# A change to a kernel

A Trainium2 kernel in raw Bass. Each change is traced through the code before it is run; then its result is given, and at the end why.

## The inputs

From the reference program:

~~~python
D_MODEL = 2048
BATCH = 1
SEQ = 512
DEPTH = 1
D_MIX = D_MODEL
WIDTH_A = D_MIX // 2
WIDTH_B = D_MIX - WIDTH_A
CHUNK = 128
HEADS_A = 8
DH_A = WIDTH_A // HEADS_A
HEADS_B = 16
DH_B = WIDTH_B // HEADS_B
Q_BLOCK = 128
EPS = 1e-6
SPLIT_SIZES = (WIDTH_A, WIDTH_A, WIDTH_A, WIDTH_B, WIDTH_B, WIDTH_B, WIDTH_B, HEADS_B)
D_IN = sum(SPLIT_SIZES)
DEPTH_2 = 2
GRID_W = 64
CTX_LEN = 256
GLA_HEADS = 4
GLA_DK = 256
GLA_DV = 256
GLA_KEY_W = GLA_HEADS * GLA_DK
GLA_VAL_W = GLA_HEADS * GLA_DV
GLA_GATE_RANK = 16
GLA_TAU = 16.0
GLA_CHUNK = 64
CONV_W = D_MODEL // 2
CONV_K = 3
POOL_W = D_MODEL
POOL_WINDOWS = (2, 4, 8, 16)
POOL_GROUP = POOL_W // len(POOL_WINDOWS)
E_SIZES = (GLA_KEY_W, GLA_VAL_W, GLA_GATE_RANK, GLA_GATE_RANK, GLA_KEY_W, GLA_VAL_W,
           CONV_W, CONV_W, CONV_W, CONV_W)
E_IN = sum(E_SIZES)
E_STATE_COLS = GLA_KEY_W + GLA_VAL_W + 2 * GLA_GATE_RANK
E_MIX = GLA_VAL_W + CONV_W
O_IN = 2 * POOL_W
LN_EPS = 1e-5
_drawn_inputs = setup_inputs
def setup_inputs(seed=0):
    out = dict(first_inputs(seed))
    for name, value in second_inputs(seed + 1).items():
        if name != "x":
            out[name + "_2"] = value
    return out
def setup_inputs(seed=0):
    import zlib
    import numpy as np
    out = dict(_drawn_inputs(seed))
    spreads = {}
    factors = {'b_ada': 4.917,
     'ln_v_b': 8.0,
     'ctx_2': 8.0,
     'c_ctx_2': 8.0,
     'b_ada_2': 6.424,
     'w_gate_f_2': 8.0,
     'b_gate_f_2': 8.0,
     'w_gate_b_2': 8.0,
     'b_gate_b_2': 8.0,
     'gla_norm_w_2': 47.913,
     'pool_scale_2': 46.305}
    for name, (base, spread) in spreads.items():
        noise = np.random.default_rng([zlib.crc32(name.encode()), seed]).standard_normal(out[name].shape)
        drawn = base * np.exp(spread * noise) if base else spread * noise
        out[name] = jnp.asarray(drawn.astype(out[name].dtype))
    for name, factor in factors.items():
        out[name] = (out[name] * factor).astype(out[name].dtype)
    return out
~~~

## The kernel

This version passes the check below. Parts that the changes do not touch are left out, as marked.

~~~python
import numpy as np
import concourse.bass as bass
from concourse import mybir
P = 128
D = 2048
S = 512
SC = 256
KT = D // P
GC = 512
NT = S // P
NTC = SC // P
EPS, LN_EPS = 1e-6, 1e-5
ALPHA = float(np.float32(4.0 ** 0.25))
TAU = 16.0
HEADS_A, HEADS_B, DH_B = 8, 16, 64
# ... lines 16 to 22 left out
def plan():
    g = []
    def add(name, w, col, n, mode, operand, kt=KT, tile0=0, tok=S, width=GC):
        for i in range(n):
            g.append(dict(name=name, i=i, n=n, w=w, col=col + GC * i, width=width, mode=mode,
                          operand=operand, kt=kt, tile0=tile0 + 4 * i if kt < KT else 0, tok=tok, part=None))
# ... lines 29 to 67 left out
GROUPS, FIRST, CHUNKS = plan()
DVE_EVAC = ("wo1", "wo2", "wo3", "xp", "pool")
N_START = 8
VEC = {}
# ... lines 72 to 74 left out
    VEC[_n] = _at
# ... lines 76 to 84 left out
def early(n):
    if n and GROUPS[n - 1]["operand"] == GROUPS[n]["operand"] or GROUPS[n]["name"] == "cr":
        return 0
    return min(GROUPS[n]["kt"], KT - 4)
def attention_first(k):
    return FIRST[("ua", "ga")[k]]
def level_tiles(n):
    return T_HEAD + sum(T_LEVEL[:n + 1]) if n >= 0 else T_HEAD + n + 1
N_CONST = 7 * P + S
TMP = 0
# ... lines 95 to 101 stand in the diff
    2048, 2560, 3072, 7168, 8192, 9216, 10240, 11264, 13312, 15360, 15872)
AT_CONV, CONV_SLOTS = 3072, 7
AT_ROWS, AT_GATE = 2048, 4352
AT_OUT = 8704
ARENA = 17408
class Build:
    def __init__(self, nc, A, out):
# ... lines 109 to 114 left out
        self.Y = sb("Y", [P, KT, S])
# ... lines 116 to 122 left out
        self.vec = sb("vec", [P, NVEC])
        self.mod = sb("mod", [P, 144 + 32])
        self.bf = sb("bf", [P, 1])
        self.small = sb("small", [P, 96])
        self.arena = sb("arena", [P, ARENA])
        self.ps = nc.alloc_psum_tensor("ps", [P, 8, GC], f32)
        c = self.const
        self.ident, self.ones = c[:, 0:P], c[:, P:2 * P]
# ... lines 131 to 137 left out
        self.c_sp = nc.dram_tensor("conv_spill", (P, 2 * GLA_HEADS, 4 * S), f32, kind="Internal").ap()
        self.sems = {}
        self.bank_free = [self.sem("even_banks_free"), self.sem("odd_banks_free")]
# ... lines 141 to 143 left out
    def at(self, word, *shape):
        n = 1
        for k in shape:
            n *= k
        assert word + n <= ARENA, (word, shape)
        v = self.arena[:, word:word + n]
        if len(shape) == 2:
            v = v.rearrange("p (a b) -> p a b", a=shape[0])
        if len(shape) == 3:
            v = v.rearrange("p (a b c) -> p a b c", a=shape[0], b=shape[1])
        return v
    def sem(self, name):
        if name not in self.sems:
            self.sems[name] = self.nc.alloc_semaphore(name)
        return self.sems[name]
# ... lines 159 to 170 left out
def sync_program(B, sp):
    A, sem, at = B.A, B.sem, B.at
    rows = B.Y[:, 15, :].rearrange("p (r c) -> p r c", c=P)
    loads = 0
    def vector(name, src):
        nonlocal loads
        k, n = VEC[name], src.shape[0]
        while n:
            r, q = divmod(k, P)
            m = min(n, P - q)
            sp.dma_start(rows[q:q + m, r, :], src[0:m, :]).then_inc(sem("rows_in"), 16)
# ... lines 182 to 184 left out
    cut = lambda a: a.rearrange("(k p) -> k p", p=P)
# ... lines 186 to 202 left out
    for n in range(64):
        pair, kt = divmod(n, KT)
        if n >= 8:
            sp.wait_ge(sem("acc_step"), start_step(n - 8))
        sp.dma_start(ring[:, n % 8, :], w_ada[:, kt, pair * 1024:(pair + 1) * 1024]).then_inc(B.start_in[n % 8], 16)
        if n == 7:
            sp.dma_start(at(AT_X_TOK, NT, D), A["x"][0].rearrange("(n p) d -> p n d", p=P)).then_inc(sem("x_in"), 16)
# ... lines 210 to 214 left out
    sp.dma_start(B.x_sp, B.Y[:, :, :]).then_inc(sem("spilled"), 16)
    def spill_stream(m):
        sp.wait_ge(sem("scaled"), 4 * (m + 1))
        sp.dma_start(B.x_sp, B.Y[:, :, :]).then_inc(sem("spilled"), 16)
# ... lines 219 to 226 left out
    def modulation(n, m):
# ... lines 228 to 235 left out
        sp.dma_start(B.a_raw[:, m % 2, :, :], src[:, 2 * m:2 * m + 2, c:c + GC]).then_inc(B.a_in[m % 2], 16)
    def stream(n, middle=None):
        pairs = GROUPS[n]["kt"] // 2
        before = n and GROUPS[n - 1]["part"] is not None
# ... lines 240 to 256 left out
    def residual(n):
        i = GROUPS[n]["i"]
        if i == 0:
            if GROUPS[n]["name"] == "wo2":
                sp.wait_ge(sem("conv_done"), 8)
            sp.wait_ge(sem("spilled"), 16 * (1 + ("wo1", "wo2", "wo3").index(GROUPS[n]["name"])))
            sp.wait_ge(B.bank_free[(n - 1) % 2], (n - 1) // 2 + 1)
        else:
            sp.wait_ge(B.bank_free[(n - 1) % 2], (n - 1) // 2 + 1)
        sp.dma_start(at(AT_XRES, 4, S), B.x_sp[:, 4 * i:4 * i + 4, :]).then_inc(sem("residual_in"), 16)
    def attention_turn(r, k):
# ... lines 268 to 273 left out
        for m in range(KT // 2):
            slot = (g["kc"] // 2 + m) % RAW
            sp.wait_ge(sem("lo_done"), r * 16 + (g["kc"] + 2 * m - 2 * RAW + 2))
            sp.dma_start(B.w_raw[:, slot, :, :],
                         B.weight(g)[:, 2 * m:2 * m + 2, bass.ds(r * GC + g["col"], GC)]).then_inc(B.w_in[slot], 16)
# ... lines 279 to 282 left out
    def state_stores():
# ... lines 284 to 291 left out
    def beside_store(k, i):
        sp.wait_ge(sem("beside_left"), i * 8 + (4 * k + 8))
        rows = B.c_sp[:, 2 * i + k, :] if isinstance(i, int) else \
            B.c_sp[:, bass.ds(i * 2 + k, 1), :].rearrange("p o w -> p (o w)")
        sp.dma_start(rows, B.a_raw[:, :, :, :].rearrange("p a b c -> p (a b c)")).then_inc(sem("beside_stored"), 16)
    def head_turn(i):
        g = GROUPS[FIRST["beside"]]
        for m in range(KT):
            slot = (g["kc"] // 2 + m) % RAW
            sp.wait_ge(sem("lo_done"), i * 32 + (g["kc"] + 2 * m - 2 * RAW + 2))
            col = g["col"] + m // 8 * GC
            cols = slice(col, col + GC) if isinstance(i, int) else bass.ds(i * 2 * GC + col, GC)
            sp.dma_start(B.w_raw[:, slot, :, :], B.weight(g)[:, 2 * (m % 8):2 * (m % 8) + 2, cols])\
# ... lines 305 to 313 stand in the diff
    def state_in():
        sp.wait_ge(sem("states_spilled"), 16)
        sp.wait_ge(sem("gates_cleared"), 2)
        head_loads(0)
    def conv_loads(i, m):
# ... lines 319 to 323 left out
        if 0 <= j < 8:
            if j >= CONV_SLOTS:
                sp.wait_ge(sem("conv_done"), j - CONV_SLOTS + 1)
# ... lines 327 to 334 stand in the diff
                 A["b_s"].rearrange("o h t -> o (h t)").to_broadcast([P, HEADS_A * P])).then_inc(sem("bs_in"), 16)
    names = [x["name"] for x in GROUPS]
    for n, name in enumerate(names):
# ... lines 338 to 344 left out
        if name in ("ua", "ga"):
            if g["i"] == 0:
                with sp.Fori(0, 2) as r:
# ... lines 348 to 353 stand in the diff
                sp.dma_start(at(TMP, 2, 1024)[:, r, :], A[v].to_broadcast([P, 1024])).then_inc(sem("ln_rows_in"), 16)
        if name == "q" and g["i"] == 0:
# ... lines 356 to 358 left out
            for b in range(NT):
                sp.dma_start(at(AT_FQ, NT, HEADS_B)[:, b, :],
# ... lines 361 to 371 left out
    for k in range(2):
        sp.wait_ge(sem(f"out_done_{k}"), 16 * NT // 2)
# ... lines 374 to 379 left out
def start_step(n):
    pair, kt = divmod(n, KT)
    return 34 * pair + 2 + 2 * (kt + 1)
def pool_program(B, pool):
    nc, sem, at = B.nc, B.sem, B.at
    n = FIRST["wo1"]
    pool.wait_ge(B.bank_free[n % 2], n // 2 + 1)
# ... lines 387 to 390 left out
    nc.gpsimd.memset(B.small[0:1, 95:96], 0.0).then_inc(sem("gates_cleared"), 1)
# ... lines 392 to 396 left out
    nc.gpsimd.memset(B.small[0:1, 95:96], 0.0).then_inc(sem("gates_cleared"), 1)
def scalar_program(B, act):
    nc, sem, at, ps, Y = B.nc, B.sem, B.at, B.ps, B.Y
    ACT = mybir.ActivationFunctionType
    f32 = mybir.dt.float32
    Act = nc.scalar.activation
    def high_tile(c, width):
        raw, fill = c // 2 % RAW, c // (2 * RAW)
        if c % 2 == 0:
            act.wait_ge(B.w_in[raw], 16 * (fill + 1))
        if c >= RING:
            act.wait_ge(sem("w_used"), c - RING + 1)
        Act(B.w_hi[:, c % RING, 0:width], B.w_raw[:, raw, c % 2, 0:width], ACT.Copy).then_inc(sem("hi_done"), 1)
    def step(n, t):
        c, k, width = GROUPS[n]["kc"], GROUPS[n]["kt"], GROUPS[n]["width"]
        after = GROUPS[n + 1]["width"] if n + 1 < len(GROUPS) else 0
# ... lines 413 to 416 left out
    def ahead(n):
        c, k, width = GROUPS[n]["kc"], GROUPS[n]["kt"], GROUPS[n]["width"]
        after = GROUPS[n + 1]["width"] if n + 1 < len(GROUPS) else 0
        if k == KT and after == width and not early(n):
            with act.Fori(0, 2) as r:
                for t in range(c + 4, c + 12):
# ... lines 423 to 426 left out
                    Act(B.w_hi[:, t % RING, 0:width], B.w_raw[:, raw, t % 2, 0:width],
                        ACT.Copy).then_inc(sem("hi_done"), 1)
# ... lines 429 to 439 left out
    def split_hi(operand, src, tok=S, tiles=KT, ready=None):
        if operand:
            last = max(x["kc"] + x["kt"] for x in GROUPS if x["operand"] == operand - 1)
            act.wait_ge(sem("w_used"), last)
        for t in range(tiles):
# ... lines 445 to 452 stand in the diff
    def from_y(operand, first=0, tiles=KT):
# ... lines 454 to 460 stand in the diff
                act.wait_ge(sem("centred"), 4 * (m - 2) + j + 1)
            elif m == 1:
                n = FIRST["wo1"] + j
                act.wait_ge(B.bank_free[n % 2], n // 2 + 1)
            if m == 0:
                act.wait_ge(sem("x_turned"), 4 * j + 4)
            k = 4 * m + j
            if j >= 2:
                act.wait_ge(sem("squares_summed"), k - 1)
# ... lines 470 to 487 stand in the diff
    Act(B.vec[:, 0:48], B.vec[:, 0:48], ACT.Silu).then_inc(sem("vec_ready"), 1)
# ... lines 489 to 498 stand in the diff
            if i == 0:
                gla_scalar(B, act)
# ... lines 501 to 510 left out
        free = B.bank_free[n % 2]
        if name not in DVE_EVAC:
            act.wait_ge(sem("w_used"), g["kc"] + g["kt"])
# ... lines 514 to 522 stand in the diff
            act.wait_ge(sem("bf_in"), 16)
            Act(f, ps[96:112, bank, :], ACT.Identity, bias=B.bf[96:112, :]).then_inc(free, 1)
            nc.scalar.drain()
            Act(f2, f, ACT.Abs)
            nc.scalar.drain()
# ... lines 528 to 533 stand in the diff
            Act(at(AT_K, 8, S)[:, 4 * i:4 * i + 4, :], banks, ACT.Copy).then_inc(free, 1)
        if name == "v":
# ... lines 536 to 542 stand in the diff
            Act(at(TMP, 4, S), banks, ACT.Silu).then_inc(sem("tmp_full"), 1)
            nc.scalar.drain().then_inc(free, 1)
        if name == "gb" and i == 1:
            act.wait_ge(sem("mixer_out"), 1)
            from_y(1)
        if name == "wo1" and i == 3:
            from_mod(2, SC)
        if name == "cr":
            Act(B.arena[0:32, AT_RC:AT_RC + SC], ps[0:32, bank, 0:SC], ACT.Copy).then_inc(free, 1)
            norm(1)
        if name == "ck":
            Act(at(AT_KC, NTC, 1024)[:, :, i * GC:(i + 1) * GC], ps[:, bank:bank + 2, :], ACT.Copy).then_inc(free, 1)
        if name == "cv":
            Act(at(AT_VC, NTC, 1024)[:, :, i * GC:(i + 1) * GC], ps[:, bank:bank + 2, :], ACT.Copy).then_inc(free, 1)
# ... lines 557 to 559 left out
        if name == "r":
            act.wait_ge(sem("gates_cleared"), 2)
            Act(B.arena[0:32, AT_RT:AT_RT + S], ps[0:32, bank, :], ACT.Copy).then_inc(free, 1)
        if name == "ek":
            Act(Y[:, 4 * i:4 * i + 4, :], banks, ACT.Copy).then_inc(free, 1)
        if name == "eq":
            Act(Y[:, 8 + 4 * i:12 + 4 * i, :], banks, ACT.Copy, scale=DK ** -0.5).then_inc(free, 1)
        if name == "ev":
            Act(at(AT_VE, NT, 1024)[:, :, i * GC:(i + 1) * GC], banks, ACT.Copy).then_inc(free, 1)
# ... lines 569 to 571 left out
                act.wait_ge(sem("pooled"), 4)
                from_y(6)
        if name == "egb" and i == 1:
# ... lines 575 to 582 stand in the diff
    norm(3)
    for t in range(NT):
        for j in range(4):
# ... lines 586 to 589 left out
            Act(at(AT_OUT, 2, D)[:, t % 2, j * GC:(j + 1) * GC], ps[:, k % 4, :], ACT.Copy).then_inc(sem("out_taken"), 1)
# ... lines 591 to 595 left out
def attention_scalar(B, act, k):
    nc, sem, at, ps, Y = B.nc, B.sem, B.at, B.ps, B.Y
    ACT = mybir.ActivationFunctionType
    Act = nc.scalar.activation
# ... lines 600 to 604 left out
    with act.Fori(0, 2) as i:
        made = 4
        def high_to(tiles):
            nonlocal made
            while made < tiles:
# ... lines 610 to 613 left out
                Act(B.w_hi[:, c % RING, :], B.w_raw[:, c // 2 % RAW, c % 2, :], ACT.Copy).then_inc(sem("hi_done"), 1)
# ... lines 615 to 617 left out
        Act(at(AT_QST, 2, S), Y[:, bass.ds(i * 2 + (4 * k + 8), 2), :], ACT.Copy).then_inc(sem("staged"), 1)
        Act(at(AT_KST, 2, S), at(AT_K, 8, S)[:, bass.ds(i * 2 + 4 * k, 2), :], ACT.Copy).then_inc(sem("staged"), 1)
        for u in range(17):
            if u < 16:
                w = P * (u % 4 + 1)
                act.wait_ge(sem("logits"), i * 16 + (32 * k + u + 9))
                Act(logit[:, u % 2, 0:w], logit[:, u % 2, 0:w], ACT.Exp, bias=B.small[:, 8 + u % 2:9 + u % 2],
                    accum_out=B.small[:, 16 + u:17 + u]).then_inc(sem("probs"), 1)
            if u == 11:
                pair_out(B, act, i, k, 0)
            if u >= 1:
                w = P * ((u - 1) % 4 + 1)
                act.wait_ge(sem("p_turned"), i * 16 + (32 * k + u + 2))
                act.wait_ge(sem("pv"), i * 16 + (32 * k + u))
# ... lines 632 to 643 stand in the diff
    act.wait_ge(B.sem("o_turned"), i * 2 + (4 * k + q + 3))
    act.sem_inc(B.sem("scalar_passed"), 1)
    B.nc.scalar.activation(B.Y[:, bass.ds(i * 2 + (4 * k + q + 8), 1), :], B.ps[:, 6:7, :],
                           mybir.ActivationFunctionType.Copy).then_inc(B.sem("o_taken"), 1)
def context_scalar(B, act):
    nc, sem, at, ps = B.nc, B.sem, B.at, B.ps
    ACT = mybir.ActivationFunctionType
    Act = nc.scalar.activation
    tc = at(AT_TC, 8, GC)
# ... lines 653 to 655 left out
    Act(tc, tc, ACT.Exp, scale=-1.0)
    nc.scalar.drain()
    Act(tc, tc, ACT.Ln, bias=1.0).then_inc(sem("ctx_log"), 1)
    act.wait_ge(sem("ctx_sums"), 1)
    act.wait_ge(sem("ctx_gates"), 1)
    Act(tc, ps[:, :, :], ACT.Exp, scale=1.0 / TAU).then_inc(sem("ctx_decays"), 1)
    act.wait_ge(sem("ctx_states"), 1)
    Act(at(AT_STO, 8, GC), ps[:, :, :], ACT.Copy).then_inc(sem("states_out"), 1)
def gla_scalar(B, act):
    nc, sem, at, ps, Y = B.nc, B.sem, B.at, B.ps, B.Y
    ACT = mybir.ActivationFunctionType
    Act = nc.scalar.activation
# ... lines 668 to 676 left out
    with act.Fori(0, GLA_HEADS) as i:
        made = 4
        def high_to(tiles):
            nonlocal made
            while made < tiles:
# ... lines 682 to 685 left out
                Act(B.w_hi[:, c % RING, :], B.w_raw[:, c // 2 % RAW, c % 2, :], ACT.Copy).then_inc(sem("hi_done"), 1)
                made += 1
        def leave(k):
# ... lines 689 to 691 left out
            for b in range(4):
                Act(out[:, b, :], ps[:, b, :], ACT.Copy).then_inc(sem("beside_left"), 1)
# ... lines 694 to 697 left out
        Act(M[:, 1, :, :], Y[:, bass.ds(i * 2 + 8, 2), :], ACT.Copy).then_inc(sem("head_staged"), 1)
# ... lines 699 to 702 left out
        Act(tmp, tmp, ACT.Exp, scale=-1.0)
        high_to(6)
        nc.scalar.drain()
        Act(tmp, tmp, ACT.Ln, bias=1.0).then_inc(sem("g_log"), 1)
        high_to(8)
        act.wait_ge(sem("totals"), i + 1)
        Act(B.small[:, 16:32], tot, ACT.Exp, scale=1.0 / TAU).then_inc(sem("block_decays"), 1)
        for n in range(2 * len(LEVELS)):
# ... lines 711 to 714 left out
            Act(seg[:, :, h:2 * h], seg[:, :, h:2 * h], ACT.Exp, scale=1.0 / TAU).then_inc(sem("decays"), 1)
# ... lines 716 to 724 left out
        Act(tmp[:, 2:4, :], E, ACT.Exp, scale=1.0 / TAU).then_inc(sem("cross_decays"), 1)
        high_to(32)
        act.wait_ge(sem("cross_scores"), i + 1)
        for j in range(NT):
            if j:
                last = Act(am[:, j, 0:P * j], ps[:, 4 + j, 0:P * j], ACT.Copy)
            if j < NT - 1:
                last = Act(am[:, j, P * (j + 1):S], ps[:, 4 + j, P * (j + 1):S], ACT.Copy)
        last.then_inc(sem("cross_taken"), 1)
        high_to(34)
        act.wait_ge(sem("o_mm"), i + 1)
# ... lines 736 to 742 stand in the diff
    nc.scalar.drain().then_inc(B.bank_free[FIRST["egb"] % 2], GLA_HEADS)
def tensor_program(B, pe):
    nc, sem, at, ps, Y = B.nc, B.sem, B.at, B.ps, B.Y
    f32 = mybir.dt.float32
    mm = nc.tensor.matmul
    def turn(out, src, rows=P):
        return nc.tensor.transpose(out, src, B.ident[0:rows, 0:rows])
# ... lines 750 to 755 left out
    def tile_products(g, n, slot, t, taken=None, left=None):
# ... lines 757 to 760 left out
        if g["mode"] == "T":
            w, tok = g["width"], g["tok"]
# ... lines 763 to 773 left out
        else:
            for j in range(g["tok"] // P):
# ... lines 776 to 778 left out
                rows = slice(j * P, j * P + P)
# ... lines 780 to 783 left out
    def group(n, r=None):
        g = GROUPS[n]
        c = lambda v, per: v if r is None else r * per + v
        if n >= 2:
            pe.wait_ge(B.bank_free[n % 2], c(n // 2, 1))
# ... lines 789 to 791 left out
        for t in range(g["kt"]):
            pe.wait_ge(sem("lo_done"), c(g["kc"] + t + 1, 32))
            pe.wait_ge(sem("op_tile"), KT * g["operand"] + g["tile0"] + t + 1)
            tile_products(g, n, (g["kc"] + t) % RING, t, taken if t == 0 else None).then_inc(sem("w_used"), 1)
            if hook and t == 5:
                o = ordinal(n)
                pe.wait_ge(sem("part_tile"), c(KT * o, 2 * KT))
                pe.wait_ge(B.bank_free[(n - 1) % 2], c((n - 1) // 2 + 1, 1))
                reduce_parts((o - 1) % 2, ps[:, 4 * ((n + 1) % 2) + 3, :]).then_inc(sem("part_summed"), 1)
    def norm_sums(m):
        if m >= 2:
# ... lines 803 to 810 stand in the diff
        for j in range(4):
            pe.wait_ge(sem("squared"), 4 * m + j + 1)
            for t in range(4):
                last = mm(ps[:, 7, :], B.ones, sqr[:, j % 2, t, :], start=j + t == 0, stop=j + t == 6)
            last.then_inc(sem("squares_summed"), 1)
    rows = Y[:, 15, :].rearrange("p (r c) -> p r c", c=P)
# ... lines 817 to 820 left out
        last = turn(ps[:, 0, r * P:r * P + k], rows[0:k, r, :], k)
# ... lines 822 to 832 left out
        last = turn(ps[:, 5 + h // 4, h % 4 * P:(h % 4 + 1) * P], at(AT_WS_RAW, HEADS_A, P)[:, h, :])
# ... lines 834 to 861 left out
    for n in range(F["cr"] - 2, F["cr"]):
        pe.wait_ge(B.bank_free[n % 2], n // 2 + 1)
# ... lines 864 to 894 left out
    for t in range(NT):
        for j in range(4):
            k = 4 * t + j
            pe.wait_ge(sem("scaled"), 4 * 3 + j + 1)
# ... lines 899 to 903 left out
def mixer_tensor(B, pe):
    nc, sem, at, ps, Y = B.nc, B.sem, B.at, B.ps, B.Y
    mm = nc.tensor.matmul
# ... lines 907 to 913 stand in the diff
            last = mm(ps[:, h, b * P:(b + 1) * P], at(AT_VA, NT, 1024)[:, b, h * P:(h + 1) * P],
                      at(AT_WST, HEADS_A, P)[:, h, :], start=True, stop=True)
# ... lines 916 to 921 left out
def attention_tensor(B, pe, k, tile_products):
    nc, sem, at, ps = B.nc, B.sem, B.at, B.ps
    mm = nc.tensor.matmul
# ... lines 925 to 927 left out
    with pe.Fori(0, 2) as i:
# ... lines 929 to 939 left out
        for s in range(18):
            if s < 16:
                pair, half, b = s // 8, s // 4 % 2, s % 4
                rows = slice(DH_B * half, DH_B * (half + 1))
                pe.wait_ge(sem("score_slots"), i * 16 + (32 * k + s + 1))
                mm(ps[:, 4 + s % 2, 0:P * (b + 1)], queries[rows, pair, b * P:(b + 1) * P],
                   keys[rows, pair, 0:P * (b + 1)], start=True, stop=True).then_inc(sem("scores"), 1)
# ... lines 947 to 971 left out
def context_tensor(B, pe):
    nc, sem, at, ps = B.nc, B.sem, B.at, B.ps
    mm = nc.tensor.matmul
    for n in (FIRST["cv"], FIRST["cv"] + 1):
        pe.wait_ge(B.bank_free[n % 2], n // 2 + 1)
    pe.wait_ge(sem("part_taken"), ordinal(FIRST["ck"] + 1))
    pe.wait_ge(sem("ctx_gates_in"), 64)
    pe.wait_ge(sem("normed"), 8)
# ... lines 980 to 1007 left out
def gla_tensor(B, pe, tile_products):
    nc, sem, at, ps = B.nc, B.sem, B.at, B.ps
    mm = nc.tensor.matmul
# ... lines 1011 to 1014 left out
    for n in (FIRST["ev"], FIRST["ev"] + 1):
        pe.wait_ge(B.bank_free[n % 2], n // 2 + 1)
# ... lines 1017 to 1094 left out
def vector_program(B, dve):
    nc, sem, at, ps, Y = B.nc, B.sem, B.at, B.ps, B.Y
    ALU, AX = mybir.AluOpType, mybir.AxisListType
    f32 = mybir.dt.float32
    V = nc.vector
# ... lines 1100 to 1123 left out
        after = GROUPS[n + 1]["width"] if n + 1 < len(GROUPS) else 0
# ... lines 1125 to 1137 left out
        after = GROUPS[n + 1]["width"] if n + 1 < len(GROUPS) else 0
# ... lines 1139 to 1155 left out
    def conv_tile(j):
# ... lines 1157 to 1166 left out
        V.scalar_tensor_tensor(out=v[:, :, 1:], in0=u[:, :, :-1], scalar=tap[0], in1=v[:, :, 1:],
                               op0=ALU.mult, op1=ALU.add)
        V.drain()
        V.scalar_tensor_tensor(out=v[:, :, :-1], in0=u[:, :, 1:], scalar=tap[2], in1=v[:, :, :-1],
                               op0=ALU.mult, op1=ALU.add)
        V.drain()
        V.tensor_tensor(Y[:, 8 + j, :], x[:, 2, :], x[:, 0, :], ALU.mult).then_inc(sem("conv_done"), 1)
# ... lines 1174 to 1179 left out
    def put_part(part, sums, col):
        bias = B.vec[:, VEC["b_ada"] + 4 * part:VEC["b_ada"] + 4 * part + 4]
# ... lines 1182 to 1185 left out
    def split_lo(t, src, tok=S, signal=True):
# ... lines 1187 to 1190 left out
    def modulate(operand, shift, scale, src, tok=S, ready=None):
        if operand:
            dve.wait_ge(sem("w_used"), last_use(operand - 1))
# ... lines 1194 to 1198 left out
        for t in range(KT + 2):
            if t < KT:
                if t >= 4:
                    dve.wait_ge(sem("op_tile"), KT * operand + t - 3)
                if ready:
                    ready(t)
                V.tensor_scalar(buf[:, t % 4, 0:tok], src(t), B.mod[:, scale + t:scale + t + 1],
                                B.mod[:, shift + t:shift + t + 1], ALU.mult, ALU.add).then_inc(sem("modulated"), 1)
            if t >= 2:
                u = t - 2
                dve.wait_ge(sem("op_high"), KT * operand + u + 1)
                dve.wait_ge(sem("modulated"), base + u + 1)
                split_lo(u, buf[:, u % 4, 0:tok], tok)
                if 4 <= u < 4 + early(n):
                    step(n, u - 4)
    def split_y(operand):
        V.drain().then_inc(sem("mixer_out" if operand != 6 else "pooled_all"), 1)
        dve.wait_ge(sem("w_used"), last_use(operand - 1))
        n = first_use(operand)
        clear_sums(n)
        for t in range(KT):
            dve.wait_ge(sem("op_high"), KT * operand + t + 1)
# ... lines 1221 to 1227 stand in the diff
            for j in range(4):
                y = Y[:, 4 * j:4 * j + 4, :]
                V.scalar_tensor_tensor(out=y, in0=ps[:, 3:4, :].to_broadcast([P, 4, S]), scalar=-1.0 / D, in1=y,
                                       op0=ALU.mult, op1=ALU.add).then_inc(sem("centred"), 1)
        dve.wait_ge(sem("squares_summed"), 4 * m + 4)
# ... lines 1233 to 1245 stand in the diff
        base = 34 * pair
        if pair >= 2:
            dve.wait_ge(sem("start_summed"), pair - 1)
        for v in range(2):
            V.memset(B.acc[:, pair % 2, v, :], 0.0).then_inc(sem("acc_step"), 1)
        if pair == 0:
            dve.wait_ge(sem("vec_ready"), 1)
        with dve.Fori(0, 2) as r:
            for s in range(8):
                dve.wait_ge(B.start_in[s], r * 16 + 16 * (2 * pair + 1))
                for v in range(2):
                    dve.wait_ge(sem("acc_step"), r * 16 + (base + 2 * s + v + 1))
                    sums = B.acc[:, pair % 2, v, :]
                    V.scalar_tensor_tensor(out=sums, in0=ring[:, s, v * GC:(v + 1) * GC],
                                           scalar=B.vec[:, bass.ds(r * 8 + (VEC["c"] + s), 1)], in1=sums,
                                           op0=ALU.mult, op1=ALU.add).then_inc(sem("acc_step"), 1)
# ... lines 1262 to 1266 left out
    V.tensor_tensor(B.mod[:, 0:32], ps[:, 0, 0:32], B.vec[:, VEC["b_ada"]:VEC["b_ada"] + 32], ALU.add)
    V.drain()
    V.tensor_scalar(B.mod[:, 16:32], B.mod[:, 16:32], 1.0, None, ALU.add)
# ... lines 1270 to 1279 stand in the diff
    for c in range(4):
        low_tile(c, GC)
    modulate(0, 0, 16, y_tile, ready=scaled(0))
    for n, g in enumerate(GROUPS):
# ... lines 1284 to 1294 left out
        free = B.bank_free[n % 2]
        banks = ps[:, bank:bank + 4, :]
# ... lines 1297 to 1306 stand in the diff
                    V.bn_stats(stats[:, b, 6 * h:6 * h + 6], va[:, b, h * GC:(h + 1) * GC])
            V.drain()
            for b in range(NT):
                V.bn_aggr(B.small[:, 64 + 2 * b:66 + 2 * b], stats[:, b, :])
# ... lines 1311 to 1329 stand in the diff
            V.scalar_tensor_tensor(out=f, in0=f, scalar=0.0, in1=B.arena[96:112, AT_FQ:AT_FQ + S],
                                   op0=ALU.min, op1=ALU.subtract)
# ... lines 1332 to 1334 left out
            V.tensor_scalar(f, B.arena[96:112, AT_FQ:AT_FQ + S], -1.0, None, ALU.mult).then_inc(sem("f_summed"), 1)
# ... lines 1336 to 1345 left out
        if name in TMP_USERS:
# ... lines 1347 to 1351 left out
            V.tensor_tensor(Y[:, t:t + 4, :], Y[:, t:t + 4, :], at(TMP, 4, S), ALU.mult).then_inc(sem("tmp_free"), 1)
# ... lines 1353 to 1356 left out
        if name in ("wo1", "wo2", "wo3"):
# ... lines 1358 to 1360 left out
            x = at(AT_XRES, 4, S)
            if k:
                V.tensor_scalar(x, x, ALPHA, None, ALU.mult)
                V.drain()
            for t in range(4):
                f = 4 * i + t
                last = V.scalar_tensor_tensor(out=Y[:, f, :], in0=ps[:, bank + t, :],
# ... lines 1368 to 1379 stand in the diff
        if name == "cr":
            norm(1)
        if name == "cv" and i == 1:
# ... lines 1383 to 1388 stand in the diff
        if name == "pool":
            if i == 0:
                m = FIRST["gt"] + 3
                for k in (m - 1, m):
                    dve.wait_ge(B.bank_free[k % 2], k // 2 + 1)
            for t in range(4):
                f = 4 * i + t
                last = V.scalar_tensor_tensor(out=Y[:, f, :], in0=ps[:, bank + t, :],
                                              scalar=B.vec[:, VEC["pool_s"] + f:VEC["pool_s"] + f + 1],
                                              in1=at(AT_GATE, KT, S)[:, f, :], op0=ALU.mult, op1=ALU.mult)
# ... lines 1399 to 1401 left out
def attention_vector(B, dve, k):
    nc, sem, at, ps, Y = B.nc, B.sem, B.at, B.ps, B.Y
    ALU, AX = mybir.AluOpType, mybir.AxisListType
    V = nc.vector
# ... lines 1406 to 1411 left out
    with dve.Fori(0, 2) as i:
# ... lines 1413 to 1423 left out
        for u in range(18):
# ... lines 1425 to 1442 left out
            if u >= 2:
# ... lines 1444 to 1450 left out
                V.tensor_scalar(o_tok[:, o // 8, o % 4, DH_B * (o // 4 % 2):DH_B * (o // 4 % 2 + 1)],
                                ps[:, 7, DH_B * (o % 2):DH_B * (o % 2 + 1)],
                                B.small[:, 32 + o:33 + o], None, ALU.mult).then_inc(sem("o_scaled"), 1)
# ... lines 1454 to 1459 left out
def context_vector(B, dve):
    nc, sem, at, ps = B.nc, B.sem, B.at, B.ps
    ALU = mybir.AluOpType
    V = nc.vector
# ... lines 1464 to 1466 left out
        V.scalar_tensor_tensor(out=la[:, b:b + 4, :], in0=ps[:, b:b + 4, :], scalar=0.0, in1=tc[:, b:b + 4, :],
                               op0=ALU.min, op1=ALU.subtract)
    V.drain().then_inc(sem("ctx_gates"), 1)
    dve.wait_ge(sem("ctx_decays"), 1)
    for n in (FIRST["ck"], FIRST["ck"] + 1):
        dve.wait_ge(B.bank_free[n % 2], n // 2 + 1)
# ... lines 1473 to 1476 left out
def gla_vector(B, dve):
    nc, sem, at, ps, Y = B.nc, B.sem, B.at, B.ps, B.Y
    ALU = mybir.AluOpType
    V = nc.vector
# ... lines 1481 to 1489 left out
    with dve.Fori(0, GLA_HEADS) as i:
# ... lines 1491 to 1504 left out
        V.scalar_tensor_tensor(out=tmp, in0=ps[:, 4:8, :], scalar=0.0, in1=tmp, op0=ALU.min, op1=ALU.subtract)
# ... lines 1506 to 1573 left out
        for n, (x, b, d, k) in enumerate(((M[:, 1, :, :], 0, 0, 1), (M[:, 0, :, :], 3, 0, 2),
                                          (tmp[:, 0:2, :], 0, 1, 1), (tmp[:, 2:4, :], 3, 1, 2))):
            V.tensor_tensor(primed[:, n, :, :], x[:, :, b * P:(b + 1) * P],
                            dec[:, d, :, k:k + 1].to_broadcast([P, 2, P]), ALU.mult)
        V.drain().then_inc(sem("cross_weighted"), 1)
        c8 = lambda d: B.small[:, 32 + 8 * d:40 + 8 * d].unsqueeze(2).to_broadcast([P, 8, P])
        V.tensor_tensor(t8(E), t8(M[:, 0, :, :]), c8(0), ALU.mult)
        V.tensor_tensor(t8(at(AT_QB, 2, S)), t8(tmp[:, 0:2, :]), c8(1), ALU.mult)
        V.drain().then_inc(sem("state_queries"), 1)
        low_to(34)
        dve.wait_ge(sem("o_summed"), i + 1)
# ... lines 1585 to 1592 stand in the diff
                                   op0=ALU.mult, op1=ALU.mult)
        V.drain().then_inc(sem("heads_done"), 1)
        low_to(36)
def pool_vector(B, dve, i, banks, free):
    nc, sem, at, Y = B.nc, B.sem, B.at, B.Y
    ALU = mybir.AluOpType
    V = nc.vector
    x = at(TMP, 4, S)
# ... lines 1601 to 1619 left out
        last = V.scalar_tensor_tensor(out=out[:, :, r, :], in0=out[:, :, r, :], scalar=1.0 / (b - a),
                                      in1=g[:, :, r, :], op0=ALU.mult, op1=ALU.subtract)
    last.then_inc(sem("pooled"), 1)
def model_kernel(nc, A, out):
    B = Build(nc, A, out)
# ... lines 1625 to 1641 left out
def constants():
    i = np.arange(P)
    row, col = i[:, None], i[None, :]
# ... lines 1645 to 1650 left out
    for h in LEVELS:
        pair = (row // (2 * h) == col // (2 * h)) & (row // h != col // h)
# ... lines 1653 to 1671 left out
~~~

## The check

Each version is built for the chip and then run in the instruction-level simulator with its race detector on. The run must end, and the outputs must be finite and agree with the reference within bounds. A version can fail by a data race, a semaphore race, a deadlock, NaN or inf, wrong values, a read of memory that it has not written, or a refusal by the build. The simulator fills memory that was never written with NaN and refuses most reads of bytes that still belong to an earlier tile.

## Change 1, to the kernel above

~~~diff
--- before.py
+++ after.py
@@ -95,7 +95,7 @@
 AT_X_TOK, AT_START, AT_WS_RAW = 0, 8192, 16384
 AT_VA, AT_K, AT_V, AT_WST, AT_BS, AT_F, AT_FQ = 2048, 6144, 10240, 14336, 15360, 16384, 16896
 AT_NEGF, AT_LOGIT, AT_PT, AT_OTOK, AT_QST, AT_KST = 2048, 3072, 4096, 5120, 14336, 15360
-AT_XRES, AT_SQ, AT_RSTD = 2048, 4096, 8192
+AT_XRES, AT_SQ, AT_RSTD, AT_SUM = 2048, 4096, 8192, 12544
 AT_CTOK, AT_KC, AT_VC, AT_RC, AT_WGC = 8704, 8704, 10752, 12800, 13056
 AT_LAC, AT_TC, AT_STO = 0, 4096, 13056
 AT_RT, AT_WG, AT_VE, AT_ST, AT_VH, AT_G, AT_E, AT_M, AT_AM, AT_R, AT_QB = (
@@ -305,9 +305,10 @@
                 .then_inc(B.w_in[slot], 16)
             if m == 1 and isinstance(i, int):
                 state_in()
-            if m == 5 and not isinstance(i, int):
+            if m == 3 and not isinstance(i, int):
                 sp.wait_ge(sem("o_mm"), i)
                 head_loads(i)
+            if m == 5 and not isinstance(i, int):
                 beside_store(1, i - 1)
             if m == 12:
                 beside_store(0, i)
@@ -327,8 +328,7 @@
             src = B.c_sp.rearrange("p (v h) (t s) -> p v (h t) s", v=4, t=4)
             sp.dma_start(at(AT_CONV, CONV_SLOTS, 4, S)[:, j % CONV_SLOTS, :, :], src[:, :, j, :])\
                 .then_inc(B.sem(f"conv_in_{j}"), 16)
-    middles = {FIRST["r"]: state_stores,
-               FIRST["xp"]: lambda: spill_stream(2)}
+    middles = {FIRST["r"]: state_stores}
     sp.wait_ge(sem("masks_made"), 1)
     sp.wait_ge(sem("acc_step"), start_step(63))
     sp.dma_start(at(AT_BS, 1, HEADS_A * P)[:, 0, :],
@@ -348,6 +348,8 @@
                     attention_turn(r, name == "ga")
             continue
         stream(n, middles.get(n))
+        if name == "xp" and g["i"] == 0:
+            spill_stream(2)
         if name == "va" and g["i"] == 1:
             sp.wait_ge(sem("op_tile"), KT)
             for r, v in enumerate(("ln_v_g", "ln_v_b")):
@@ -445,8 +447,10 @@
             Act(B.op_hi[:, t, 0:tok], src(t), ACT.Copy).then_inc(sem("op_high"), 1)
             if 4 <= t < 4 + early(first_use(operand)):
                 step(first_use(operand), t - 4)
-    def from_mod(operand, tok=S):
+    def from_mod(operand, tok=S, m=None):
         def src(t):
+            if m is not None and t % 4 == 0 and t < 12:
+                gains(m, t // 4 + 1)
             act.wait_ge(sem("modulated"), modulated(operand) + t + 1)
             return at(TMP, 4, S)[:, t % 4, 0:tok]
         split_hi(operand, src, tok)
@@ -454,7 +458,7 @@
         def src(t):
             return Y[:, t, :]
         split_hi(operand, src)
-    def norm(m):
+    def norm(m, chunks=4):
         sqr = at(AT_SQ, 2, 2048)
         for j in range(4):
             if m >= 2:
@@ -470,18 +474,26 @@
             Act(sqr[:, j % 2, :], Y[:, 4 * j:4 * j + 4, :].rearrange("p a b -> p (a b)"),
                 ACT.Square).then_inc(sem("squared"), 1)
         act.wait_ge(sem("variance"), m + 1)
-        Act(at(AT_RSTD, 1, S)[:, 0, :], at(AT_RSTD, 1, S)[:, 0, :], ACT.Sqrt).then_inc(sem("deviation"), 1)
+        r = at(AT_RSTD, 1, S)[:, 0, :]
+        Act(r, r, ACT.Ln)
+        nc.scalar.drain()
+        Act(r, r, ACT.Exp, scale=-0.5).then_inc(sem("deviation"), 1)
+        if m == 0:
+            for c in range(4):
+                high_tile(c, GC)
+        for j in range(chunks):
+            gains(m, j)
+    def gains(m, j):
         gain = VEC["norm_g"] if m == 0 else VEC["final_g"] if m == 1 else VEC["ln_g"] + 16 * (m - 2)
-        for j in range(4):
-            act.wait_ge(sem("normed"), 4 * m + j + 1)
-            for t in range(4 * j, 4 * j + 4):
-                scale = B.vec[:, gain + t:gain + t + 1]
-                if m < 2:
-                    last = Act(Y[:, t, :], Y[:, t, :], ACT.Copy, scale=scale)
-                else:
-                    b = VEC["ln_b"] + 16 * (m - 2) + t
-                    last = Act(Y[:, t, :], Y[:, t, :], ACT.Identity, scale=scale, bias=B.vec[:, b:b + 1])
-            last.then_inc(sem("scaled"), 1)
+        act.wait_ge(sem("normed"), 4 * m + j + 1)
+        for t in range(4 * j, 4 * j + 4):
+            scale = B.vec[:, gain + t:gain + t + 1]
+            if m < 2:
+                last = Act(Y[:, t, :], Y[:, t, :], ACT.Copy, scale=scale)
+            else:
+                b = VEC["ln_b"] + 16 * (m - 2) + t
+                last = Act(Y[:, t, :], Y[:, t, :], ACT.Identity, scale=scale, bias=B.vec[:, b:b + 1])
+        last.then_inc(sem("scaled"), 1)
     act.wait_ge(sem("columns"), 1)
     Act(B.vec[:, :], ps[:, 0, 0:NVEC], ACT.Copy)
     nc.scalar.drain()
@@ -489,10 +501,8 @@
     for t in range(KT):
         act.wait_ge(sem("turned"), t + 1)
         Act(Y[:, t, :], ps[:, 1 + t % 4, :], ACT.Copy).then_inc(sem("x_turned"), 1)
-    norm(0)
-    for s in range(4):
-        high_tile(s, GC)
-    from_mod(0)
+    norm(0, 1)
+    from_mod(0, m=0)
     for n, g in enumerate(GROUPS):
         name, i = g["name"], g["i"]
         if name == "beside":
@@ -514,9 +524,6 @@
         banks = ps[:, bank:bank + 4, :]
         if name == "va":
             Act(at(AT_VA, NT, 1024)[:, :, i * GC:(i + 1) * GC], banks, ACT.Gelu).then_inc(free, 1)
-            if i == 1:
-                act.wait_ge(sem("value_variance"), 1)
-                Act(B.small[:, 0:4], B.small[:, 0:4], ACT.Sqrt).then_inc(sem("value_deviation"), 1)
         if name == "f":
             f = B.arena[96:112, AT_F:AT_F + S]
             f2 = B.arena[96:112, AT_FQ:AT_FQ + S]
@@ -528,6 +535,8 @@
             Act(f2, f2, ACT.Exp, scale=-1.0)
             nc.scalar.drain()
             Act(f2, f2, ACT.Ln, bias=1.0).then_inc(sem("f_log"), 1)
+            act.wait_ge(sem("value_variance"), 1)
+            Act(B.small[:, 0:4], B.small[:, 0:4], ACT.Sqrt).then_inc(sem("value_deviation"), 1)
         if name == "q":
             Act(Y[:, 8 + 4 * i:12 + 4 * i, :], banks, ACT.Copy, scale=DH_B ** -0.5).then_inc(free, 1)
         if name == "k":
@@ -536,7 +545,7 @@
             Act(at(AT_V, NT, 1024)[:, :, i * GC:(i + 1) * GC], banks, ACT.Copy).then_inc(free, 1)
             if i == 1:
                 nc.scalar.drain()
-                act.wait_ge(sem("value_normed"), 1)
+                act.wait_ge(sem("value_normed"), 2)
                 act.wait_ge(sem("mixing"), HEADS_A)
         if name in TMP_USERS:
             act.wait_ge(sem("tmp_free"), tmp_uses(n) + 1)
@@ -575,8 +584,8 @@
             act.wait_ge(sem("mixer_out"), 2)
             from_y(4)
         if name == "wo2" and i == 3:
-            norm(2)
-            from_mod(5)
+            norm(2, 1)
+            from_mod(5, m=2)
         if name == "pool" and i == 3:
             act.wait_ge(sem("mixer_out"), 3)
             from_y(7)
@@ -632,12 +641,12 @@
                 Act(p_t[:, (u - 1) % 2, 0:w], ps[:, 6, 0:w], ACT.Copy).then_inc(sem("p_taken"), 1)
             high_to(u + 3)
         high_to(20)
-        pair_out(B, act, i, k, 1)
         act.wait_ge(sem("w_used"), i * 16 + (kc + KT))
         act.wait_ge(sem("tmp_free"), i + (2 * k + 1))
         for b in range(4):
             Act(at(TMP, 4, S)[:, b, :], ps[:, b, :], ACT.Silu if k else ACT.Gelu).then_inc(sem("gate_left"), 1)
         nc.scalar.drain().then_inc(sem("tmp_full"), 1)
+        pair_out(B, act, i, k, 1)
     for n in range(2):
         nc.scalar.drain().then_inc(B.bank_free[n], 1)
 def pair_out(B, act, i, k, q):
@@ -736,7 +745,9 @@
         Act(tmp[:, 0:2, :], ps[:, 4:6, :], ACT.Square).then_inc(sem("o_squared"), 1)
         high_to(35)
         act.wait_ge(sem("o_variance"), i + 1)
-        Act(at(AT_R, 1, S), at(AT_R, 1, S), ACT.Sqrt).then_inc(sem("o_deviation"), 1)
+        Act(at(AT_R, 1, S), at(AT_R, 1, S), ACT.Ln)
+        nc.scalar.drain()
+        Act(at(AT_R, 1, S), at(AT_R, 1, S), ACT.Exp, scale=-0.5).then_inc(sem("o_deviation"), 1)
         leave(1)
         high_to(36)
     nc.scalar.drain().then_inc(B.bank_free[(FIRST["egb"] - 1) % 2], GLA_HEADS)
@@ -803,8 +814,9 @@
             name = ("wo2", "wo3")[m - 2]
             for n in (FIRST[name] + 2, FIRST[name] + 3):
                 pe.wait_ge(B.bank_free[n % 2], n // 2 + 1)
-            for t in range(KT):
-                last = mm(ps[:, 3, :], B.ones, Y[:, t, :], start=t == 0, stop=t == KT - 1)
+            pe.wait_ge(sem("tiles_added"), m - 1)
+            for t in range(2):
+                last = mm(ps[:, 3, :], B.ones, at(AT_SUM, 2, S)[:, t, :], start=t == 0, stop=t == 1)
             last.then_inc(sem("summed"), 1)
     def norm_squares(m):
         sqr = at(AT_SQ, 2, 4, S)
@@ -907,7 +919,7 @@
     for n in (FIRST["v"], FIRST["v"] + 1):
         pe.wait_ge(B.bank_free[n % 2], n // 2 + 1)
     pe.wait_ge(sem("part_taken"), ordinal(FIRST["v"] + 1))
-    pe.wait_ge(sem("value_normed"), 1)
+    pe.wait_ge(sem("value_normed"), 2)
     pe.wait_ge(sem("ws_masked"), 1)
     for h in range(HEADS_A):
         for b in range(NT):
@@ -1221,7 +1233,7 @@
             split_lo(t, Y[:, t, :])
             if 4 <= t < 4 + early(n):
                 step(n, t - 4)
-    def norm(m):
+    def norm(m, chunks=4):
         eps = EPS if m < 2 else LN_EPS
         if m >= 2:
             dve.wait_ge(sem("summed"), m - 1)
@@ -1233,13 +1245,13 @@
         r = at(AT_RSTD, 1, S)
         V.tensor_scalar(r[:, 0, :], ps[:, 7, :], 1.0 / D, eps, ALU.mult, ALU.add).then_inc(sem("variance"), 1)
         dve.wait_ge(sem("deviation"), m + 1)
-        V.reciprocal(r[:, 0, :], r[:, 0, :])
-        V.drain()
         if m == 0:
             dve.wait_ge(sem("spilled"), 16)
-        for j in range(4):
-            y = Y[:, 4 * j:4 * j + 4, :]
-            V.tensor_tensor(y, y, r.to_broadcast([P, 4, S]), ALU.mult).then_inc(sem("normed"), 1)
+        for j in range(chunks):
+            norm_chunk(j)
+    def norm_chunk(j):
+        y = Y[:, 4 * j:4 * j + 4, :]
+        V.tensor_tensor(y, y, at(AT_RSTD, 1, S).to_broadcast([P, 4, S]), ALU.mult).then_inc(sem("normed"), 1)
     V.memset(B.small[:, :], 0.0)
     ring = at(AT_START, 8, 1024)
     for pair in range(4):
@@ -1270,10 +1282,12 @@
     dve.wait_ge(sem("ws_turned"), 1)
     V.tensor_tensor(at(AT_WST, HEADS_A, P), ps[:, 5:7, :].rearrange("p b (h t) -> p (b h) t", t=P),
                     B.tri_le.unsqueeze(1).to_broadcast([P, HEADS_A, P]), ALU.mult).then_inc(sem("ws_masked"), 1)
-    norm(0)
+    norm(0, 1)
     def scaled(m):
         def ready(t):
             if t % 4 == 0:
+                if m != 1 and t < 12:
+                    norm_chunk(t // 4 + 1)
                 dve.wait_ge(sem("scaled"), 4 * m + t // 4 + 1)
         return ready
     y_tile = lambda t: Y[:, t, :]
@@ -1297,10 +1311,10 @@
         if name in DVE_EVAC:
             dve.wait_ge(sem("w_used"), g["kc"] + g["kt"])
             V.drain()
-        if name == "va" and i == 1:
-            for k in range(2):
-                dve.wait_ge(B.bank_free[(n - 1 + k) % 2], (n - 1 + k) // 2 + 1)
-            va = at(AT_VA, NT, 1024)
+        va = at(AT_VA, NT, 1024)
+        if name == "f":
+            for k in range(FIRST["va"], FIRST["va"] + 2):
+                dve.wait_ge(B.bank_free[k % 2], k // 2 + 1)
             stats = B.small[:, 16:16 + 48].rearrange("p (a s) -> p a s", s=12)
             for b in range(NT):
                 for h in range(2):
@@ -1311,19 +1325,24 @@
             V.drain()
             mv = B.small[:, 64:72].rearrange("p (a b) -> p a b", b=2)
             V.tensor_scalar(B.small[:, 0:4], mv[:, :, 1], EPS, None, ALU.add).then_inc(sem("value_variance"), 1)
+        if name == "q" and i == 0:
             dve.wait_ge(sem("value_deviation"), 1)
             V.reciprocal(B.small[:, 4:8], B.small[:, 0:4])
             V.drain()
-            dve.wait_ge(sem("ln_rows_in"), 32)
-            rows = at(TMP, 2, 1024)
             for b in range(NT):
                 V.tensor_scalar(va[:, b, :], va[:, b, :], B.small[:, 64 + 2 * b:65 + 2 * b], B.small[:, 4 + b:5 + b],
                                 ALU.subtract, ALU.mult)
             V.drain()
-            V.tensor_tensor(va, va, rows[:, 0:1, :].to_broadcast([P, NT, 1024]), ALU.mult)
+        if name in ("q", "k") and (name, i) != ("q", 0):
+            dve.wait_ge(sem("ln_rows_in"), 32)
+            row = at(TMP, 2, 1024)[:, (name == "k"):(name == "k") + 1, :]
+            halves = (0, 2) if name == "q" else (2 * i,)
+            for b in halves:
+                last = V.tensor_tensor(va[:, b:b + 2, :], va[:, b:b + 2, :], row.to_broadcast([P, 2, 1024]),
+                                       ALU.mult if name == "q" else ALU.add)
+            if name == "k":
+                last.then_inc(sem("value_normed"), 1)
             V.drain()
-            V.tensor_tensor(va, va, rows[:, 1:2, :].to_broadcast([P, NT, 1024]), ALU.add)\
-                .then_inc(sem("value_normed"), 1)
         if name == "f":
             dve.wait_ge(sem("f_log"), 1)
             f = B.arena[96:112, AT_F:AT_F + S]
@@ -1368,12 +1387,23 @@
                                               scalar=B.mod[:, gate + f:gate + f + 1], in1=x[:, t, :],
                                               op0=ALU.mult, op1=ALU.add)
             last.then_inc(free, 1)
+            if k:
+                V.drain()
+                pair = at(AT_SUM, 2, S)
+                if i == 0:
+                    V.tensor_tensor(pair, Y[:, 0:2, :], Y[:, 2:4, :], ALU.add)
+                else:
+                    for f in (4 * i, 4 * i + 2):
+                        V.tensor_tensor(pair, pair, Y[:, f:f + 2, :], ALU.add)
+                        V.drain()
+                if i == 3:
+                    V.drain().then_inc(sem("tiles_added"), 1)
             if name == "wo1" and i == 3:
                 def turned(t):
                     dve.wait_ge(sem("ctx_turned"), t + 1)
                 modulate(2, 144, 160, lambda t: ps[:, t % 4, 0:SC], SC, ready=turned)
             if name == "wo2" and i == 3:
-                norm(2)
+                norm(2, 1)
                 modulate(5, 96, 112, y_tile, ready=scaled(2))
             if name == "wo3" and i == 3:
                 norm(3)
@@ -1383,6 +1413,8 @@
             context_vector(B, dve)
             modulate(3, 48, 64, y_tile, ready=scaled(1))
         if name == "xp":
+            dve.wait_ge(sem("spilled"), 48)
+            V.drain()
             pool_vector(B, dve, i, banks, free)
         if name == "gt" and i == 3:
             split_y(6)
@@ -1585,8 +1617,6 @@
         R = at(AT_R, S)
         V.tensor_scalar(R, ps[:, 6, :], 1.0 / DK, LN_EPS, ALU.mult, ALU.add).then_inc(sem("o_variance"), 1)
         dve.wait_ge(sem("o_deviation"), i + 1)
-        V.reciprocal(R, R)
-        V.drain()
         for a in range(2):
             V.scalar_tensor_tensor(out=Y[:, bass.ds(i * 2 + a, 1), :], in0=ps[:, 4 + a:5 + a, :],
                                    scalar=B.vec[:, VEC["gla_w"] + a:VEC["gla_w"] + a + 1], in1=R.unsqueeze(1),
~~~

### Trace

1. Hunks in order.
 - `AT_SUM = 12544` is a new arena address.
 - In `head_turn`, `head_loads(i)` with its `o_mm` wait moves from m=5 to m=3. `beside_store(1, i - 1)` stays at m=5.
 - `spill_stream(2)` moves from the middle of xp 0's stream to after it (`x_sp`, `spilled`).
 - Scalar `norm` gains `chunks`, and `gains(m, j)` can be called from `from_mod` (`normed`, `scaled`). Sqrt becomes Ln, drain, Exp(-0.5). The first four high tiles move before the gains.
 - The value Sqrt moves from va to f. `value_normed` waits become 2.
 - `pair_out(..., 1)` moves behind the gate evacuation (bank 6, `o_taken`).
 - GLA `AT_R` takes Ln/Exp, and its reciprocal goes.
 - `norm_sums` reads two `AT_SUM` tiles after `tiles_added`.
 - Vector: `norm_chunk` moves into `scaled(m)`, value normalisation spreads over f, q, k, sums are added in wo2/wo3, and xp waits for `spilled` 48.

2. AT_SUM space. `at(AT_SUM, 2, S)` covers words 12544 to 13568, below 17408. XRES is 2048 to 4096, SQ 4096 to 8192, RSTD 8192 to 8704, and GATE is 4352 + 8192 = 12544, exactly adjacent. The conv slots, 3072 to 17408, do overlap. Can a conv tile be live at wo2? `residual` waits `conv_done` 8 before the first load, and the vector evacuation consumes that load. AT_OUT, 8704 to 12800, overlaps by 256 words. Its writes follow norm(3), which follows `summed` 2, so the reads are over.

3. AT_SUM values. i=0 writes Y0+Y2 and Y1+Y3. i=1 adds Y[4:6] and Y[6:8], i=2 tiles 8 to 11, i=3 tiles 12 to 15. All 16 tiles enter once. Is i=0's write visible at i=1? The `V.drain()` under `if k` at i=1 stands between, and the adds inside a group are drained. `tiles_added` reaches 1 at wo2 and 2 at wo3; the waits are m-1 = 1 and 2. Does wo3 i=0 overwrite while TensorE still reads? The vector engine passed `summed` 1 in norm(2). The definition of `k` is not printed, but its test already guards the ALPHA multiply. Bank 3 is still guarded by the two `bank_free` waits.

4. Chunked norm 0. Vector: chunk 0 gives `normed` 1. Scalar: four `high_tile` calls, then `gains(0,0)` gives `scaled` 1. Vector `low_tile` finds its high tiles. At t=0 vector issues chunk 1 (`normed` 2) and waits `scaled` 1; scalar at t=0 runs gains 1 (`scaled` 2) and then waits `modulated` 1. At t=4 scalar waits `normed` 3. Can vector reach t=4? Its last need is u=1, `op_high` 2, already given. It issues chunk 2 and waits `scaled` 2, given at t=0. At t=8 chunk 3 gives `normed` 4 against a wait on `scaled` 3, which scalar supplied at t=4. At t=12 `scaled` 4 comes from scalar's t=8. No cycle.

5. Chunked norm 2. The counts shift by 8: chunk 0 gives `normed` 9, and the last gives `scaled` 12. The interleaved `step` calls begin at t=4 on scalar and u=4 (t=6) on vector, so at vector t=7 high tiles 0 and 1 of the early set are wanted; scalar made them at t=4 and 5, before it stops at t=8. The ring waits inside `step` are left out. `m != 1` keeps norm 1 whole, matching its four scalar gains. RSTD stays live through t=8. GATE later covers 8192 to 8704, but gt products need the last `op_tile`, issued after t=8. For norm 0, AT_K covers it only at group k.

6. RSTD arithmetic. exp(-0.5 ln v) is 1/sqrt(v), and v carries a positive eps. A drain separates Ln from Exp on the same bytes. The Trainium skill's vector page says a same-engine dependent read needs more than the per-op pipeline flush, and its ScalarE accumulator example is the same hazard; the explicit drain is that ordering here. Vector waits `deviation`, so the removed drain guarded only its own reciprocal. The GLA version is the same with `o_deviation`.

7. Spill. At xp 0 SP finishes its stream, then waits `scaled` 12, which depends only on steps up to t=8 of operand 5. Could vector's new `spilled` 48 wait block that? Vector reaches it after modulate(5). Work ahead for xp 1 can need loads that SP issues after the spill, but issuing the spill needs no xp evacuation. The spill reads Y; the first later Y writer is the pool path, behind `spilled` 48. The total is 16 times three spills, and wo3 waits 48. The Trainium skill's DMA page makes only the full count mean landed data, and 48 is the full count.

8. Value path. At f vector waits both va banks' frees, computes stats, drains, aggregates, drains, and gives `value_variance`. Then it waits `f_log`. Scalar gives `f_log` before it waits `value_variance`, so the order is safe. At q 0 vector waits `value_deviation`, takes the reciprocal, drains, normalises, drains. q 1 multiplies halves 0 and 2; k 0 adds blocks 0,1; k 1 adds blocks 2,3. That is four blocks once each. `[P,1,1024]` broadcast to `[P,2,1024]` fits. The boolean slice bounds act as 0 and 1, then 1 and 2; their acceptance as indices is ordinary Python.
 Do the TMP rows survive until k 1? The next TMP gate writers come after v 1, where scalar waits `value_normed` 2. TensorE's mixer also waits 2. VA (2048 to 6144) does not meet K (6144 to 10240) or V (10240 to 14336). NEGF at 2048 overlaps VA; its load lines are left out. `small` 0:4 and 64:72 must last from f to q 0; the printed attention uses come later.

9. `pair_out` move. The gate copies read banks 0 to 3 and the pair copy bank 6, with `o_turned` still waited. Could the gate wait need `o_taken`? `w_used` at kc+KT is the last product; the TensorE lines that order it against the pair turn are left out. `tmp_free` i + 2k+1 needs the previous iteration's multiply, by when its `pair_out` is reachable without SP or TMP. The final drains before `bank_free` put the last Y copy ahead of gb's gate.

10. Head loads. At head i, m=3, SP has issued the loads of tiles 0 to 7. The preceding head's scalar and vector need `high_to(34)` and `low_to(34)` before its output step, two tiles of the next head, loaded at m=0. So `o_mm` ≥ i can be met, and the freed buffers keep the same wait. `beside_store` keeps its count i*8 - 8 + 12 on the runtime path and its place after the head loads.

11. Weighing. No printed line yields a cycle, an uncovered overlap or a wrong count. The riskiest new access is the AT_SUM pair over old conv slots, closed by the `conv_done` 8 wait before the residual load. What remains open is the unprinted TensorE order around bank 6 and the unprinted NEGF load. The version is expected to pass.

Verdict before the run: it passes the check (chance of passing: 80 in 100).

### Result

The version passed the check.

## Why change 1 passed

A near version deadlocked:

~~~text
DeadlockException: Deadlock detected!
simulate(): machine quiescent with 22 timeline(s) still parked — deadlock:
  core 0 I-14234: parked on SemWait { wait: SyncWait { sync_type: semaphore, id: 127, ant_name: Some("lo_done"), wait_mode: sem_ge_imm, wait_value: Some(1), wait_reg: None }, receive_overhead_ns: 12 }
  core 0 I-200: parked on SemWait { wait: SyncWait { sync_type: semaphore, id: 127, ant_name: Some("lo_done"), wait_mode: sem_ge_imm, wait_value: Some(2), wait_reg: None }, receive_overhead_ns: 0 }
[cut]
~~~

From that version to this one (the hunks that bear on the fault; 3 others are left out):

~~~diff
--- before.py
+++ after.py
@@ -447,6 +448,8 @@
             if 4 <= t < 4 + early(first_use(operand)):
                 step(first_use(operand), t - 4)
-    def from_mod(operand, tok=S):
+    def from_mod(operand, tok=S, m=None):
         def src(t):
+            if m is not None and t % 4 == 0 and t < 12:
+                gains(m, t // 4 + 1)
             act.wait_ge(sem("modulated"), modulated(operand) + t + 1)
             return at(TMP, 4, S)[:, t % 4, 0:tok]
@@ -456,5 +459,5 @@
             return Y[:, t, :]
         split_hi(operand, src)
-    def norm(m):
+    def norm(m, chunks=4):
         sqr = at(AT_SQ, 2, 2048)
         for j in range(4):
@@ -476,15 +479,20 @@
         nc.scalar.drain()
         Act(r, r, ACT.Exp, scale=-0.5).then_inc(sem("deviation"), 1)
+        if m == 0:
+            for c in range(4):
+                high_tile(c, GC)
+        for j in range(chunks):
+            gains(m, j)
+    def gains(m, j):
         gain = VEC["norm_g"] if m == 0 else VEC["final_g"] if m == 1 else VEC["ln_g"] + 16 * (m - 2)
-        for j in range(4):
-            act.wait_ge(sem("normed"), 4 * m + j + 1)
-            for t in range(4 * j, 4 * j + 4):
-                scale = B.vec[:, gain + t:gain + t + 1]
-                if m < 2:
-                    last = Act(Y[:, t, :], Y[:, t, :], ACT.Copy, scale=scale)
-                else:
-                    b = VEC["ln_b"] + 16 * (m - 2) + t
-                    last = Act(Y[:, t, :], Y[:, t, :], ACT.Identity, scale=scale, bias=B.vec[:, b:b + 1])
-            last.then_inc(sem("scaled"), 1)
+        act.wait_ge(sem("normed"), 4 * m + j + 1)
+        for t in range(4 * j, 4 * j + 4):
+            scale = B.vec[:, gain + t:gain + t + 1]
+            if m < 2:
+                last = Act(Y[:, t, :], Y[:, t, :], ACT.Copy, scale=scale)
+            else:
+                b = VEC["ln_b"] + 16 * (m - 2) + t
+                last = Act(Y[:, t, :], Y[:, t, :], ACT.Identity, scale=scale, bias=B.vec[:, b:b + 1])
+        last.then_inc(sem("scaled"), 1)
     act.wait_ge(sem("columns"), 1)
     Act(B.vec[:, :], ps[:, 0, 0:NVEC], ACT.Copy)
@@ -494,8 +502,6 @@
         act.wait_ge(sem("turned"), t + 1)
         Act(Y[:, t, :], ps[:, 1 + t % 4, :], ACT.Copy).then_inc(sem("x_turned"), 1)
-    norm(0)
-    for s in range(4):
-        high_tile(s, GC)
-    from_mod(0)
+    norm(0, 1)
+    from_mod(0, m=0)
     for n, g in enumerate(GROUPS):
         name, i = g["name"], g["i"]
@@ -579,6 +585,6 @@
             from_y(4)
         if name == "wo2" and i == 3:
-            norm(2)
-            from_mod(5)
+            norm(2, 1)
+            from_mod(5, m=2)
         if name == "pool" and i == 3:
             act.wait_ge(sem("mixer_out"), 3)
~~~

The change is easiest to break in the first norm's handshake. The vector engine now runs `norm(0, 1)`, so `normed` reaches only 1. It then calls `low_tile` for four tiles, and it issues the other chunks only inside `modulate`, from `scaled(0)`.

The scalar engine therefore has to make its four high tiles without waiting for `normed` 2. `for c in range(4): high_tile(c, GC)` under `if m == 0`, `norm(0, 1)` and the `gains(m, t // 4 + 1)` call in `from_mod` ensure this. Scalar's t=0 needs `normed` 2, which vector's t=0 gives; t=4 needs 3 and t=8 needs 4. Vector needs `scaled` 1 to 4 at t=0, 4, 8 and 12, and each was raised one step earlier.

In the near version scalar ran all four gains before `high_tile`. It would stop at `normed` 2 while vector stopped in `low_tile` with no high tile, so no low tile was made. The message fits: `lo_done` is awaited at 1, likely by TensorE's first product, and at 2, likely by a weight load. The parked scalar and vector waits are in the cut part. The old `norm(2)` would have given a similar cycle later, had the run got there (not run): vector's t=0 gives `normed` 10, but scalar then waits for `normed` 11 before `from_mod(5)`, while vector at t=2 waits for the `op_high` that only `from_mod(5)` raises. The rule comes from the code.

On a chip. No chip run of this version is shown, and a pass in the simulator leaves that open.

The trace in hindsight. The forecast was right. Step 4 decided it: it puts the four `high_tile` calls before `gains(0,0)` and pairs each `normed` wait with the vector chunk that raises it, which is where the near version stopped. Step 5 repeats this for `norm(2)`. Step 11 ranks AT_SUM as the riskiest access and not this handshake, although step 4 had closed it.

Recounted and right: AT_OUT 8704 to 12800 overlaps AT_SUM by 256 words, `spilled` totals 48, and `normed` 9 and `scaled` 12 for the second chunked norm.

Steps 5 and 9 rested partly on left-out lines (the ring waits in `step`, TensorE's order around bank 6), and step 8 left the NEGF load open. The pass settles these for the simulator only.

To carry over. When one engine's work is cut into chunks that are issued later inside a loop, check that the partner engine does not wait for all the chunks before it produces what the first engine needs to reach that loop.
